# A change to a kernel

A Trainium2 kernel in raw Bass. Each change is traced through the code before it is run; then its result is given, and at the end why.

## The inputs

From the reference program:

~~~python
D_MODEL = 1024
BATCH = 1
SEQ = 1024
DEPTH = 1
SB_HEADS = 8
SB_HEAD_DIM = 64
SB_WIDTH = SB_HEADS * SB_HEAD_DIM
Q_BLOCK = 128
ML_HEADS = 4
ML_HEAD_DIM = 128
ML_WIDTH = ML_HEADS * ML_HEAD_DIM
ML_CHUNK = 64
CONV_WIDTH = 4
N_BRANCH = 2
SPLIT_SIZES = (SB_WIDTH, SB_WIDTH, SB_WIDTH, SB_WIDTH,
               ML_WIDTH, ML_WIDTH, ML_WIDTH, ML_WIDTH, ML_WIDTH,
               ML_HEADS, ML_HEADS, D_MODEL, D_MODEL)
IN_COLS = 4 * SB_WIDTH + 5 * ML_WIDTH + 2 * ML_HEADS + N_BRANCH * D_MODEL
F_GATE_OFFSET = 4 * SB_WIDTH + 5 * ML_WIDTH + ML_HEADS
DEEPNORM_ALPHA = (2.0 * DEPTH) ** 0.25
DEEPNORM_BETA = (8.0 * DEPTH) ** -0.25
LN_EPS = 1e-5
kernel_name = "hybrid_stickbreak_mlstm_deepnorm_adaln"
_drawn_inputs = setup_inputs
def setup_inputs(seed: int = 0) -> dict:
    key = jax.random.key(seed)
    ks = jax.random.split(key, 14)
    D = D_MODEL
    nrm = lambda k, shape: jax.random.normal(k, shape, jnp.float32)
    x = nrm(ks[0], (BATCH, SEQ, D))
    c = nrm(ks[1], (BATCH, D))
    w_ada = nrm(ks[2], (DEPTH, D, 3 * D)) * (0.1 * D ** -0.5)
    b_ada = 0.01 * nrm(ks[3], (DEPTH, 3 * D))
    w_in = nrm(ks[4], (DEPTH, D, IN_COLS)) * D ** -0.5
    b_in = 0.02 * nrm(ks[5], (DEPTH, IN_COLS))
    b_in = b_in.at[:, F_GATE_OFFSET:F_GATE_OFFSET + ML_HEADS].add(
        jnp.linspace(3.0, 6.0, ML_HEADS, dtype=jnp.float32))
    conv_w = nrm(ks[6], (DEPTH, CONV_WIDTH, 2 * ML_WIDTH)) * CONV_WIDTH ** -0.5
    conv_b = 0.02 * nrm(ks[7], (DEPTH, 2 * ML_WIDTH))
    ml_norm_g = 1.0 + 0.02 * nrm(ks[8], (DEPTH, ML_WIDTH))
    w_sb_proj = nrm(ks[9], (DEPTH, SB_WIDTH, D)) * (SB_WIDTH ** -0.5 * DEEPNORM_BETA)
    w_ml_proj = nrm(ks[10], (DEPTH, ML_WIDTH, D)) * (ML_WIDTH ** -0.5 * DEEPNORM_BETA)
    w_out = nrm(ks[11], (DEPTH, D, D)) * (D ** -0.5 * DEEPNORM_BETA)
    ln_g = 1.0 + 0.02 * nrm(ks[12], (DEPTH, D))
    ln_b = 0.02 * nrm(ks[13], (DEPTH, D))
    return {"x": x, "c": c, "w_ada": w_ada, "b_ada": b_ada, "w_in": w_in, "b_in": b_in,
            "conv_w": conv_w, "conv_b": conv_b, "ml_norm_g": ml_norm_g,
            "w_sb_proj": w_sb_proj, "w_ml_proj": w_ml_proj, "w_out": w_out,
            "ln_g": ln_g, "ln_b": ln_b}
def setup_inputs(seed=0):
    import zlib
    import numpy as np
    out = dict(_drawn_inputs(seed))
    spreads = {}
    factors = {'b_ada': 8.0, 'conv_b': 8.0, 'ml_norm_g': 8.0, 'ln_g': 2.89, 'ln_b': 2.747}
    for name, (base, spread) in spreads.items():
        noise = np.random.default_rng([zlib.crc32(name.encode()), seed]).standard_normal(out[name].shape)
        drawn = base * np.exp(spread * noise) if base else spread * noise
        out[name] = __import__('jax').numpy.asarray(drawn.astype(out[name].dtype))
    for name, factor in factors.items():
        out[name] = (out[name] * factor).astype(out[name].dtype)
    return out
~~~

## The kernel

This version passes the check below. Parts that the changes do not touch are left out, as marked.

~~~python
from contextlib import ExitStack
import concourse.bass as bass
from concourse import mybir
ALU = mybir.AluOpType
ACT = mybir.ActivationFunctionType
F32 = mybir.dt.float32
F32R = mybir.dt.float32r
P = 128
D = 1024
S = 1024
KT = D // P
HALF = 512
# ... lines 13 to 15 left out
NC = S // P
# ... lines 17 to 36 left out
JOB_MM = 3 * KT * 2
PRO_JOBS = 5
JOBS = ["mlk", "mlq", "mlv", "mlo", "mlz", "sbq", "sbk", "sbv", "sbz"]
JOBS_LAST = JOBS[:5] + ["gml0", "gsb0", "gsb1", "gsb2"]
NJ = len(JOBS)
# ... lines 42 to 52 left out
SLOTS = [(tb, part) for tb in range(NC) for part in range(1 if tb < 4 else 2)]
NS = len(SLOTS)
def keys(s):
# ... lines 56 to 58 left out
    return (0, HALF) if part else (HALF, (tb + 1) * P)
def n_keys(s):
    lo, hi = keys(s)
    return hi - lo
def diagonal(s):
    return SLOTS[s][1] == 0
def continues(s):
    return SLOTS[s][1] == 1
def closes(s):
    return s + 1 == NS or not continues(s + 1)
def caps(s):
    return sum(2 if diagonal(x) and n_keys(x) > P else 1 for x in range(s))
NCAP = caps(NS)
PRE = 48
PRO_K = 3
# ... lines 74 to 92 stand in the diff
             (JOB_MM * 5 + 4, 2, "z_cap", 0, 0), (JOB_MM * 5 + 20, 2, "z_log", 0, 0),
             (JOB_MM * 5 + 32, 2, "z_sum", 0, 0), (JOB_MM * 6 + 1, 2, "z_exp", 0, 0),
             (JOB_MM * 6 + 12, 2, "z_mul", 0, 0)]
    for j in range(n):
        found += [(JOB_MM * j + 24, 0, "evac", j, 0), (JOB_MM * (j + 1), 0, "evac", j, 1)]
    for c in range(2, 2 * n + 2):
        j, odd = divmod(c - 3, 2)
        found.append((JOB_MM * j + 36 + 12 * odd, 1, "split", c, 0))
    return [e[2:] for e in sorted(found) if lo < e[0] <= hi]
# ... lines 102 to 117 left out
def build_kernel(nc, x, c, w_ada, b_ada, w_in, b_in, conv_w, conv_b, ml_norm_g, w_sb_proj, w_ml_proj, w_out,
# ... lines 119 to 130 left out
    with ExitStack() as ctx:
# ... lines 132 to 135 left out
        bank = [ctx.enter_context(nc.psum_tensor(f"bank{n}", [P, HALF], F32)) for n in range(8)]
        proj_ps, z_ps, y_ps, misc_ps = bank[0:2], bank[2:4], bank[4], bank[5:8]
# ... lines 138 to 146 left out
        ident = sb("ident", [P, P])
# ... lines 148 to 154 left out
        earlier = lt("earlier", [P, P])
        barred = lt("barred", [P, P])
        sel_all = lt("sel_all", [P, NH, P])
        tok = lt("tok", [P, NC, 4, NH])
        dec = lt("dec", [P, NC, NH])
        bm = lt("bm", [P, S])
        sig = lt("sig", [P, S])
        inner = ExitStack()
        it = lambda name, shape, dt=F32: sb(name, shape, dt, inner)
        qH, qL = it("qH", [P, S], F32R), it("qL", [P, S], F32R)
        kH, kL = it("kH", [P, S], F32R), it("kL", [P, S], F32R)
        v_tok = it("v_tok", [P, NC, P])
# ... lines 167 to 173 stand in the diff
        m_vraw = it("m_vraw", [P, S])
        m_gate = it("m_gate", [P, S])
        m_ktok = it("m_ktok", [P, NC, P])
        m_vtok = it("m_vtok", [P, NC, P + 1])
        m_num = it("m_num", [P, NC, P + 1])
        m_w = it("m_w", [P, NC, P])
        m_state = it("m_state", [P, P + 1])
        m_s = it("m_s", [P, P])
        m_tmp = it("m_tmp", [P, P + 1])
        h_tok = it("h_tok", [P, 4, NC])
        h_dec = it("h_dec", [P, NC])
        h_col = it("h_col", [P, 56])
        stat = it("stat", [P, NC, 6])
        mv = it("mv", [P, NC, 2])
# ... lines 188 to 207 left out
        after = ExitStack()
        at = lambda name, shape, dt=F32: sb(name, shape, dt, after)
# ... lines 210 to 239 left out
        m_filled = [sem(f"misc_filled{n}") for n in range(2)]
        m_drained = [sem(f"misc_drained{n}") for n in range(2)]
        bm_made, bm_out, bm_in = sem("bm_made"), sem("bm_out"), sem("bm_in")
        dec_filled, dec_drained = sem("dec_filled"), sem("dec_drained")
# ... lines 244 to 247 left out
        z_done, ex_done, ez_capped = two("z_done"), two("ex_done"), two("ez_capped")
        ln_done, rem_done = two("ln_done"), two("rem_done")
        scan_done, a_done = two("scan_done"), two("a_done")
        at_filled, at_out, pv_done = two("at_filled"), two("at_out"), two("pv_done")
        y_staged, y_stored = sem("y_staged"), sem("y_stored")
        pair_split, h_cols = sem("pair_split"), sem("h_cols_done")
        conv_acc, conv_done, conv_pad = sem("conv_acc"), sem("conv_done"), sem("conv_pad")
        conv_exp, conv_cap, conv_log, conv_sig = sem("conv_exp"), sem("conv_cap"), sem("conv_log"), sem("conv_sig")
        w_sum, w_exp = sem("w_sum"), sem("w_exp")
# ... lines 257 to 273 left out
        pro_ps = [[y_ps[0:2 * NH, :], misc_ps[2][0:2 * NH, :]],
                  [proj_ps[half][:] for half in range(2)], [z_ps[half][:] for half in range(2)]]
        ada_ps = misc_ps[0]
        gate_ps = [y_ps, misc_ps[2]]
        out_ps = [proj_ps, misc_ps[0:2], z_ps]
        F_V, F_MK, F_MV, F_CHUNK, F_HN = 0, 1, 2, 3, 19
        def m_count(n, i, k):
            return i * M_PER[n] + (M_PRO[n] + k)
        def job(i, j):
# ... lines 283 to 288 stand in the diff
            return sigm if n == 0 or n > KT else yT[:, n - 1]
        wo_buffer = [raw[:, n // 2, (n % 2) * HALF:(n % 2 + 1) * HALF] for n in range(4)] + [
            w_raw[:, merge_slot(KT - 1, q)].rearrange("p k c -> p (k c)") for q in (1, 2, 3)]
        def conv_buffer(k):
            return (m_num[:, :, 0:P], sig[:].rearrange("p (c t) -> p c t", t=P))[k]
        def halves(h):
            return slice(h * HALF, (h + 1) * HALF)
# ... lines 296 to 301 left out
        def _(sp):
# ... lines 303 to 307 left out
            for row, src in rows:
                src = src.rearrange("(t p) -> t p", p=P)
                sp.dma_start(prm[row:row + src.shape[0], :], src).then_inc(params_in, 16)
# ... lines 311 to 395 left out
        def _(pool):
# ... lines 397 to 455 left out
        def _(pe):
# ... lines 457 to 462 left out
            def project(i, lo, hi, base_job=None, other_banks=0):
                for n in range(lo, hi):
                    j, r = divmod(n, JOB_MM)
                    half, r = divmod(r, JOB_MM // 2)
                    k, term = divmod(r, 3)
                    number = job(i, j) if base_job is None else base_job + j
                    first = chunk(i, 2 * j) if base_job is None else 2 * (base_job + j)
                    slot0 = (2 * PRO_JOBS + 2 * j if base_job is None else first) % 3
                    if half == 0 and term == 0 and k % 4 == 0:
                        pe.wait_ge(wL_done, first + (k // 4 + 1))
                    if r == 0:
                        pe.wait_ge(drained[half], number - other_banks)
                    if r == 0 and number == J_GATES + 1:
                        pe.wait_ge(at_out[half], NH * NS)
                    slot = (slot0 + k // 4) % 3
                    w = (wL if term == 2 else wH)[:, slot, k % 4]
                    a = (hL if term == 1 else hH)[:, k, halves(half)]
                    ins = t.matmul(banks(number)[half][:], w, a, start=(r == 0), stop=(r == JOB_MM // 2 - 1))
                    if r == JOB_MM // 2 - 1:
                        ins.then_inc(filled[half], 1)
                    elif half == 1 and r == 11:
                        ins.then_inc(w_first_used, 1)
            pe.wait_ge(consts, 5)
            pe.wait_ge(params_in, 16 * 7)
            t.transpose(misc_ps[0][:, 0:P], prm[:], ident[:]).then_inc(m_filled[0], 1)
            def ada_columns(d):
                pe.wait_ge(ada_summed, d + 1)
                pe.wait_ge(m_drained[0], d + 1)
                for what in range(2):
                    ins = t.matmul(ada_ps[:, what:what + 1], a_acc[:, d % 2, 0, what], ones[:, 0:1],
                                   start=True, stop=True)
                ins.then_inc(ada_done, 1)
            def turn_x(d):
                pe.wait_ge(x_cols_in[d], 16)
                for n in range(2):
                    if n == 0:
                        pe.wait_ge(mod_done, 2 * d + 2)
                    elif d:
                        pe.wait_ge(m_drained[n], d)
                    for q in range(4):
                        ins = t.transpose(misc_ps[n][:, q * P:(q + 1) * P], x_rows[:, 4 * n + q, d * P:(d + 1) * P],
                                          ident[:])
                    ins.then_inc(m_filled[n], 1)
            def tile_of(k, first, last):
# ... lines 507 to 509 left out
                for n in range(first, last):
                    w = [z[:, PRO_K * (k // 4) + n, k % 4, 0:P if n else 2 * NH] for z in (w_proH, w_proL)]
                    for half in range(2):
                        ins = split_product(pro_ps[n][half], w, (hH[:, k, halves(half)], hL[:, k, halves(half)]),
                                            k, KT)
                        if k == KT - 1:
                            ins.then_inc(filled[half], 1)
            def gate_columns():
                pe.wait_ge(q_exp, 3)
                for n in range(2):
                    pe.wait_ge(m_drained[n], M_PRO[n] - 1)
                    for q in range(4):
                        cc = 4 * n + q
                        ins = t.transpose(misc_ps[n][:, q * P:(q + 1) * P], r_q[:, cc * P:(cc + 1) * P], ident[:])
                    ins.then_inc(m_filled[n], 1)
                for h in range(NH):
                    ins = t.matmul(misc_ps[2][:, h * NC:(h + 1) * NC], sel_all[32:64, h, :],
                                   r_q[32:64, P - 1:S:P], start=True, stop=True)
                ins.then_inc(dec_filled, 1)
# ... lines 529 to 539 left out
            for n in range(PRO_K, PRO_JOBS):
                project(0, 0, JOB_MM, base_job=n, other_banks=1 if n == PRO_K else 0)
            gate_columns()
            def transposes(bank_no, srcs):
                for q, src in enumerate(srcs):
                    ins = t.transpose(misc_ps[bank_no][:, q * P:(q + 1) * P], src, ident[:])
                ins.then_inc(m_filled[bank_no], 1)
            def scores(i, s):
# ... lines 548 to 572 stand in the diff
                lo, hi = keys(s)
                tt = slice((tb % 4) * P, (tb % 4 + 1) * P)
                if SLOTS[s] == (4, 0):
                    pe.wait_ge(y_staged, i * 2 + 1)
                n = (hi - lo) // P
                for b in range(n):
                    j = lo // P + b
                    for h in range(2):
# ... lines 581 to 587 stand in the diff
            def mlstm_first(i, s):
                if s >= 4:
                    cc = s - 4
# ... lines 591 to 597 stand in the diff
                    if cc == 0:
                        pe.wait_ge(state_zero, i + 1)
                    t.matmul(misc_ps[1][:, 0:P + 1], m_ktok[:, cc], m_vtok[:, cc], start=True, stop=True)\
                        .then_inc(m_filled[1], 1)
# ... lines 602 to 609 stand in the diff
            def mlstm_third(i, s):
                if s == 0:
                    for n in range(2):
                        pe.wait_ge(m_drained[n], m_count(n, i, F_V))
                        if n == 0:
                            pe.wait_ge(drained[1], job(i, -2) + 1)
                        transposes(n, [next_v[:, cc * P:(cc + 1) * P] for cc in range(4 * n, 4 * n + 4)])
                if s == 2:
                    for n in range(2):
                        pe.wait_ge(m_drained[n], m_count(n, i, F_MK))
                        if n == 0:
                            pe.wait_ge(conv_done, i * 2 + 1)
                        transposes(n, [m_k[:, cc * P:(cc + 1) * P] for cc in range(4 * n, 4 * n + 4)])
                if s == 3:
                    for n in range(2):
                        pe.wait_ge(m_drained[n], m_count(n, i, F_MV))
                        if n == 0:
# ... lines 627 to 651 stand in the diff
                for n in range(2):
                    pe.wait_ge(hn_done, i * NC + 4 * n + 4)
                    pe.wait_ge(m_drained[n], m_count(n, i, F_HN))
                    transposes(n, [m_num[:, cc, 0:P] for cc in range(4 * n, 4 * n + 4)])
            for i in range(NH):
                iteration(i, i == NH - 1)
            for n in range(J_GATES + 1, J_MERGE):
                project(0, 0, JOB_MM, base_job=n, other_banks=1)
            def merge_tile(m, u, first):
                for r in range(1 if first else 0, 3):
                    kt = NH if r else KT
                    for half in range(2):
                        pe.wait_ge(drained[half], merge_job(m, r) - 1)
                        for k in range(kt):
# ... lines 666 to 672 left out
                            ins = split_product(banks(merge_job(m, r))[half][:],
                                                (wH[:, slot, k % 4], wL[:, slot, k % 4]), [z[:, k, halves(half)] for z in a], k, kt)
                            if r == 0 and half == 1 and k == 3:
                                ins.then_inc(w_first_used, 1)
                        ins.then_inc(filled[half], 1)
# ... lines 678 to 684 left out
            pe.wait_ge(dec_drained, 1)
            for n in range(2):
                t.matmul(gate_ps[n][:], ones[:], g_acc[:, halves(n)], start=True, stop=True).then_inc(gate_filled, 1)
            def out_product(n, half, k):
                y = [z[n % Y_BUFS][:, k] for z in (yH, yL)]
                ins = split_product(out_ps[n % 3][half][:], y, (hH[:, k, halves(half)], hL[:, k, halves(half)]), k, KT)
                if k == KT - 1:
                    ins.then_inc(filled[half], 1)
            for half in range(2):
                pe.wait_ge(drained[half], J_OUT - 1)
                pe.wait_ge(m_drained[half], m_count(half, NH, 0))
# ... lines 696 to 711 left out
        def _(act):
# ... lines 713 to 715 left out
            a.activation(small[:, 0:KT], cols[:, ROW_C:ROW_C + KT], ACT.Exp, scale=-1.0).then_inc(c_exp, 1)
# ... lines 717 to 735 left out
            def shifted(d):
# ... lines 737 to 739 left out
                for n in range(2):
                    act.wait_ge(m_filled[n], d + 2 - n)
                    a.activation(h_raw[:, d % 2, halves(n)], misc_ps[n][:], ACT.Identity, scale=mod[:, 1, d:d + 1],
                                 bias=mod[:, 0, d:d + 1]).then_inc(m_drained[n], 1)
                for n in range(2):
                    act.wait_ge(m_drained[n], d + 2 - n)
                a.activation(hH[:, d], h_raw[:, d % 2], ACT.Copy).then_inc(hH_done, 1)
# ... lines 747 to 766 left out
            for n in range(PRO_JOBS):
# ... lines 768 to 783 left out
                if n == 2:
                    act.wait_ge(rows_in, 16 * 8)
                    a.activation(r_e[:], r_f[:], ACT.Exp, scale=-1.0).then_inc(f_ln, 1)
                    act.wait_ge(f_ln, 1)
                    a.activation(r_e[:], r_e[:], ACT.Ln, bias=1.0).then_inc(f_ln, 1)
                if n == 3:
                    for q in range(1, 4):
                        r = slice(32 * q, 32 * q + 32)
                        act.wait_ge(q_rows, q)
                        a.activation(r_q[r, :], r_q[r, :], ACT.Exp).then_inc(q_exp, 1)
            def odds(i, s):
# ... lines 795 to 802 stand in the diff
                for h in range(2):
                    act.wait_ge(ez_capped[h], i * NCAP + caps(s + 1))
                    if s > 1:
                        act.wait_ge(a_done[h], i * NS + s - 1)
                    a.activation(rem[s % 2][h][:, 0:w], ez[s % 2][h][:, 0:w], ACT.Ln, bias=1.0).then_inc(ln_done[h], 1)
                for h in range(2):
# ... lines 809 to 820 stand in the diff
                act.dma_start(dst[:, halves(tc)], y_stage[:]).then_inc(y_stored, 16)
            def gate_exp(dst, half, number, row):
                act.wait_ge(filled[half], number + 1)
                a.activation(dst[:, halves(half)], banks(number)[half][:], ACT.Exp, bias=ncols[:, row:row + 1],
                             scale=-1.0).then_inc(drained[half], 1)
            def gate_job(m):
# ... lines 827 to 831 left out
            def tasks(i, lo, hi, last):
                for what, n, half in events(lo, hi):
                    if what == "split":
                        cc = n
                        j3, odd = divmod(cc - 3, 2)
# ... lines 837 to 849 left out
                    if what == "z_exp":
                        act.wait_ge(z_sum, i + 1)
                        a.activation(sig[:], sig[:], ACT.Exp, scale=-1.0).then_inc(sig_done, 1)
# ... lines 853 to 856 left out
                    if name[0] == "g":
                        if half == 0:
                            act.wait_ge(pair_split, i * 4 + 4)
                            act.wait_ge(sig_used, i * 2 + 1)
                            act.wait_ge(m_filled[1], m_count(1, i, F_V) + 1)
# ... lines 862 to 871 left out
                    elif name == "mlo":
                        act.wait_ge(filled[half], number + 1)
                        if half == 0:
                            act.wait_ge(m_drained[1], m_count(1, i, 0))
# ... lines 876 to 883 left out
                    else:
                        if half == 0:
                            act.wait_ge(pair_split, i * 4 + 4)
                            if name == "sbv":
                                act.wait_ge(m_filled[1], m_count(1, i, F_V) + 1)
# ... lines 889 to 891 left out
            def conv_exps(i, k):
                act.wait_ge(conv_acc, i * 4 + 2 * k + 2)
                if k:
                    act.wait_ge(sig_used, i * 2 + 1)
                a.activation(conv_buffer(k), by_chunk((m_k, m_q)[k][:]), ACT.Exp, scale=-1.0).then_inc(conv_exp, 1)
            def conv_sigmoid(i, k):
                act.wait_ge(conv_cap, i * 2 + k + 1)
                e = conv_buffer(k)
                a.activation(e, e, ACT.Ln, bias=1.0).then_inc(conv_log, 1)
                act.wait_ge(conv_log, i * 2 + k + 1)
                a.activation(e, e, ACT.Exp, scale=-1.0).then_inc(conv_sig, 1)
            def token_major(i, bank_fill, dst):
                for n in range(2):
# ... lines 905 to 933 stand in the diff
                act.wait_ge(sig_log, i * 2 + 1)
# ... lines 935 to 965 stand in the diff
                    split_high(g % 3, 16 * (g // 3 + 1), (filled[1], J_GATES))
                    act.wait_ge(sig_used, 2 * NH)
                    gate_job(GATE_0)
                for n in range(2):
                    act.wait_ge(m_drained[n], m_count(n, i, F_HN) + 1)
                dst = yml_dram[i] if isinstance(i, int) else yml_dram[bass.ds(i, 1)].rearrange("a p s -> (a p) s")
                act.dma_start(dst, m_w[:].rearrange("p a b -> p (a b)")).then_inc(yml_stored, 16)
            for i in range(NH):
                iteration(i, i == NH - 1)
            def gate_sigmoid(n):
# ... lines 976 to 979 left out
                a.activation(z[:], z[:], ACT.Exp, scale=-1.0).then_inc(g_done, 1)
            def branch_high(n):
                act.wait_ge(y_in[n % 2], 16 * (n // 2 + 1))
                a.activation(ybH[n // NH][:, n % NH], stage[:, n % 2], ACT.Copy).then_inc(yb_H, 1)
# ... lines 984 to 1018 left out
            def w_out_high(lo, hi):
                for n in range(lo, hi):
# ... lines 1021 to 1023 left out
                    a.activation(hH[:, n // 2, halves(n % 2)], wo_buffer[n % 7], ACT.Copy).then_inc(woH_done, 1)
            def y_high_first(n, rows):
                a.activation(yH[n][:, rows], yT[:, rows, n * P:(n + 1) * P], ACT.Copy).then_inc(yH_first, 1)
            def y_high(n):
                if n >= Y_BUFS:
                    act.wait_ge(filled[1], J_OUT + n - Y_BUFS + 1)
                a.activation(yH[n % Y_BUFS][:], yT[:, :, n * P:(n + 1) * P], ACT.Copy).then_inc(yH_done, 1)
# ... lines 1031 to 1056 left out
        def _(dve):
# ... lines 1058 to 1060 left out
            dve.wait_ge(m_filled[0], 1)
            link(v.tensor_copy(cols[:], misc_ps[0][:, 0:P]))
            link(v.tensor_scalar(cols[:, 0:4], cols[:, 0:4], SB_SCALE, None, ALU.mult))
            v.tensor_scalar(ncols[:], cols[:], -1.0, None, ALU.mult).then_inc(m_drained[0], 1)
            dve.wait_ge(m_drained[0], 1)
# ... lines 1066 to 1071 left out
            def ada_rows(d):
# ... lines 1073 to 1075 left out
                for k in range(KT):
                    acc, row = a_acc[:, d % 2, k % 2], a_raw[:, d % A_BUFS, k]
# ... lines 1078 to 1131 left out
            def row_columns():
# ... lines 1133 to 1143 left out
                ends = by(bm[r, :])[:, :, P - 1:P].to_broadcast((32, NC, P))
# ... lines 1145 to 1194 left out
            def split_pair(i):
                dve.wait_ge(drained[1], job(i, -3) + 1)
                for n, (src, hi, lo) in enumerate(((next_k, kH, kL), (next_q, qH, qL))):
                    v.tensor_copy(hi[:], src[:]).then_inc(pair_split, 1)
                    dve.wait_ge(pair_split, i * 4 + (2 * n + 1))
                    v.tensor_tensor(lo[:], src[:], hi[:], ALU.subtract).then_inc(pair_split, 1)
            def cap_odds(i, s):
                w = n_keys(s)
                for h in range(2):
                    e = ez[s % 2][h]
                    dve.wait_ge(ex_done[h], i * NS + s + 1)
# ... lines 1206 to 1212 left out
            def stick_left(i, s):
                w = n_keys(s)
                for h in range(2):
                    r = rem[s % 2][h]
                    dve.wait_ge(rem_done[h], i * NS + s + 1)
                    if continues(s):
                        dve.wait_ge(scan_done[h], i * NS + s)
# ... lines 1220 to 1223 left out
            def gate_y(i, tc):
                for h in range(2):
                    dve.wait_ge(pv_done[h], i * NS + (4 if tc == 0 else NS))
                dve.wait_ge(y_stored, i * 32 + (credit + 16 * tc))
                v.tensor_tensor(y_stage[:], y_ps[:], g_cur[:, halves(tc)], ALU.mult).then_inc(y_staged, 1)
            def tasks(i, lo, hi, last):
                for what, n, half in events(lo, hi):
                    if what == "split":
                        scale = SB_SCALE if (not last and n // 2 < NJ and JOBS[n // 2] == "sbq") else 1.0
                        split_low((2 * PRO_JOBS + n) % 3, chunk(i, n) + 1, scale)
                        continue
                    if what == "o_cap":
                        for h in range(2):
                            dve.wait_ge(drained[h], job(i, 3) + 1)
                        v.tensor_scalar(m_gate[:], m_gate[:], EXP_CAP, None, ALU.min).then_inc(o_capped, 1)
                    elif what == "z_cap":
                        cap_sig(i * 2 + 1)
                    elif what == "z_sum":
                        dve.wait_ge(sig_log, i * 2 + 2)
                        dve.wait_ge(o_log, i + 1)
                        v.tensor_tensor(sig[:], sig[:], m_gate[:], ALU.add).then_inc(z_sum, 1)
                    elif what == "z_mul":
                        dve.wait_ge(drained[1], job(i, 4) + 1)
                        dve.wait_ge(sig_done, i * 2 + 2)
                        v.tensor_tensor(m_gate[:], sig[:], m_vraw[:], ALU.mult).then_inc(sig_used, 1)
                        dve.wait_ge(sig_used, i * 2 + 2)
                        dve.sem_inc(m_gate_done, 1)
# ... lines 1251 to 1253 left out
            def pair_gate(i):
                dve.wait_ge(sig_done, i * 2 + 1)
                v.tensor_tensor(g_cur[:], next_g[:], sig[:], ALU.mult).then_inc(sig_used, 1)
                dve.wait_ge(sig_used, i * 2 + 1)
            def conv_sum(i, k):
                which, half = ("k", "q")[k // 2], k % 2
                dst = (m_k, m_q)[k // 2][:, halves(half)]
                tap = lambda j: h_col[:, H_TAP[which] + j:H_TAP[which] + j + 1]
                src = lambda j: conv_in[:, half * HALF + j:half * HALF + j + HALF]
                dve.wait_ge(drained[half], job(i, k // 2) + 1)
                link(v.tensor_scalar(dst, src(3), tap(3), h_col[:, H_CB[which]:H_CB[which] + 1], ALU.mult, ALU.add))
                for j in (2, 1):
                    link(v.scalar_tensor_tensor(out=dst, in0=src(j), scalar=tap(j), in1=dst, op0=ALU.mult,
                                                op1=ALU.add))
                v.scalar_tensor_tensor(out=dst, in0=src(0), scalar=tap(0), in1=dst, op0=ALU.mult, op1=ALU.add)\
                    .then_inc(conv_acc, 1)
            def conv_bound(i, k):
                dve.wait_ge(conv_exp, i * 2 + k + 1)
                v.tensor_scalar(conv_buffer(k), conv_buffer(k), EXP_CAP, None, ALU.min).then_inc(conv_cap, 1)
            def conv_silu(i, k):
                dst = (m_k, m_q)[k][:].rearrange("p (c t) -> p c t", t=P)
                dve.wait_ge(conv_sig, i * 2 + k + 1)
                v.scalar_tensor_tensor(out=dst, in0=conv_buffer(k), scalar=ML_SCALE if k else 1.0, in1=dst,
                                       op0=ALU.mult, op1=ALU.mult).then_inc(conv_done, 1)
            def chunk_weights(i):
                dve.wait_ge(bm_in, i * 16 + 16)
                u = h_tok[:, 0, :].unsqueeze(2).to_broadcast((P, NC, P))
                link(v.tensor_tensor(m_w[:], m_w[:], u, ALU.add))
                v.scalar_tensor_tensor(out=m_w[:], in0=m_w[:], scalar=0.0,
                                       in1=barred[:].unsqueeze(1).to_broadcast((P, NC, P)),
                                       op0=ALU.min, op1=ALU.add).then_inc(w_sum, 1)
            def weighted_keys(i):
                for n in range(2):
                    dve.wait_ge(m_filled[n], m_count(n, i, F_MK) + 1)
                    w = h_tok[:, 3, 4 * n:4 * n + 4].unsqueeze(2).to_broadcast((P, 4, P))
                    v.tensor_tensor(m_ktok[:, 4 * n:4 * n + 4], misc_ps[n][:].rearrange("p (a b) -> p a b", a=4), w,
                                    ALU.mult).then_inc(m_drained[n], 1)
            def chunk_scores(i, cc):
                dve.wait_ge(m_filled[0], m_count(0, i, F_CHUNK + 2 * cc) + 1)
                if cc == 0:
                    dve.wait_ge(w_exp, i + 1)
                v.tensor_tensor(m_s[:], misc_ps[0][:, 0:P], m_w[:, cc], ALU.mult).then_inc(m_drained[0], 1)
                dve.wait_ge(m_filled[1], m_count(1, i, F_CHUNK + 2 * cc) + 2)
# ... lines 1297 to 1308 stand in the diff
                if cc:
                    aggregate(cc - 1)
                dve.wait_ge(m_drained[0], m_count(0, i, F_CHUNK + 2 * cc) + 2)
                link.mark(v.bn_stats(stat[:, cc], m_num[:, cc, 0:P]))
            def newton(y, var, tmp):
                link(v.tensor_tensor(tmp, y, y, ALU.mult))
# ... lines 1315 to 1317 left out
            def norm_head(i):
# ... lines 1319 to 1321 left out
                aggregate(NC - 1)
# ... lines 1323 to 1330 left out
                for cc in range(NC):
                    v.tensor_scalar(m_num[:, cc, 0:P], m_num[:, cc, 0:P], mv[:, cc, 0:1], rr[:, cc:cc + 1],
                                    ALU.subtract, ALU.mult).then_inc(hn_done, 1)
            def gate_head(i):
                for n in range(2):
                    dve.wait_ge(m_gate_done, i + 1)
                    dve.wait_ge(m_filled[n], m_count(n, i, F_HN) + 1)
                    v.scalar_tensor_tensor(out=m_w[:, 4 * n:4 * n + 4].rearrange("p a b -> p (a b)"),
                                           in0=misc_ps[n][:], scalar=h_col[:, H_NG:H_NG + 1],
                                           in1=m_gate[:, halves(n)], op0=ALU.mult, op1=ALU.mult)\
# ... lines 1341 to 1365 stand in the diff
                tasks(i, -1, 24, last)
# ... lines 1367 to 1393 stand in the diff
                        split_low(g % 3, g + 1)
                gate_head(i)
            for i in range(NH):
                link.enter(0, 0)
                iteration(i, i == NH - 1)
                link.base, link.k = link.base + link.k, 0
# ... lines 1400 to 1432 left out
            def merge_tile(m, u, first, last):
# ... lines 1434 to 1442 left out
                row = lambda half: yT[:, bass.ds(m, 1), halves(half)].rearrange("p a s -> p (a s)")
# ... lines 1444 to 1454 left out
                for half in range(2):
# ... lines 1456 to 1461 left out
                    v.tensor_tensor(row(half), row(half), m_prod[:], ALU.add).then_inc(yT_done, 1)
# ... lines 1463 to 1494 left out
            def norm_tile(n, last):
                q, r = n % 2, n // 2
                row, c0 = res[:, q], 8 * q
# ... lines 1498 to 1528 left out
def kernel(**inputs):
# ... lines 1530 to 1534 left out
    for name in _INS:
        a = _np.ascontiguousarray(inputs[name])
        arrays[f"in_{name}"] = a
        args.append(nc.dram_tensor(f"in_{name}", a.shape, mybir.dt.from_np(a.dtype), kind="ExternalInput").ap())
# ... lines 1539 to 1542 left out
~~~

## The check

Each version is built for the chip and then run in the instruction-level simulator with its race detector on. The run must end, and the outputs must be finite and agree with the reference within bounds. A version can fail by a data race, a semaphore race, a deadlock, NaN or inf, wrong values, a read of memory that it has not written, or a refusal by the build. The simulator fills memory that was never written with NaN and refuses most reads of bytes that still belong to an earlier tile.

## Change 1, to the kernel above

~~~diff
--- before.py
+++ after.py
@@ -74,19 +74,11 @@
 PRO_CHUNKS = 2 * PRO_K
 A_BUFS = 3
 Y_BUFS = 4
-def segments():
-    at, out = PRE, []
-    for s in range(NS):
-        sizes = (8, 8, 16) if s < 3 else (7, 6, 14)
-        row = [at]
-        for n in sizes:
-            at += n
-            row.append(at)
-        out.append(row)
-    return out, JOB_MM * NJ
-def tail():
-    at = segments()[0][-1][-1]
-    return [at, at + (JOB_MM * NJ - at) // 2, JOB_MM * NJ]
+GROUPS = [PRE, 83, 118] + [148 + 26 * n for n in range(NS - 1)]
+JOBS_END = JOB_MM * 9
+def stretch(g):
+    lo, hi = (GROUPS + [JOBS_END])[g:g + 2]
+    return lo, lo + (hi - lo) // 4, lo + (hi - lo) // 2, hi
 def events(lo, hi):
     n = NJ
     found = [(JOB_MM * 4 + 4, 2, "o_cap", 0, 0), (JOB_MM * 4 + 15, 2, "o_log", 0, 0),
@@ -167,7 +159,7 @@
         g_cur = it("g_cur", [P, S])
         ez = [[it(f"ez{b}{h}", [P, HALF]) for h in range(2)] for b in range(2)]
         rem = [[it(f"rem{b}{h}", [P, HALF]) for h in range(2)] for b in range(2)]
-        at_sb = [it(f"at{h}", [P, HALF]) for h in range(2)]
+        at_sb = [[it(f"at{b}{h}", [P, HALF]) for h in range(2)] for b in range(2)]
         y_stage = it("y_stage", [P, HALF])
         conv_in = it("conv_in", [P, 4 + S])
         m_q, m_k = it("m_q", [P, S]), it("m_k", [P, S])
@@ -283,6 +275,7 @@
             return i * NJ + (PRO_JOBS + j)
         def chunk(i, c_):
             return i * 2 * NJ + (2 * PRO_JOBS + c_)
+        turned_ps = [misc_ps[2], z_ps[1]]
         def banks(number):
             return z_ps if number > J_GATES and (number - J_GATES) % 2 else proj_ps
         def gate_buffer(n):
@@ -548,25 +541,31 @@
                 tb = SLOTS[s][0]
                 lo, hi = keys(s)
                 tt, kk = slice(tb * P, (tb + 1) * P), slice(lo, hi)
+                if s == 0:
+                    pe.wait_ge(pair_split, i * 4 + 4)
                 for h in range(2):
                     r = slice(64 * h, 64 * h + 64)
-                    if s > 1:
-                        pe.wait_ge(at_out[h], i * NS + s - 1)
-                    elif s > 0:
+                    if h and s != 1:
+                        if i or s:
+                            pe.wait_ge(at_out[h], i * NS + max(s - 1, 0))
+                    elif i or s:
                         pe.wait_ge(ex_done[h], i * NS + s)
-                    elif h == 0:
-                        pe.wait_ge(pair_split, i * 4 + 4)
                     ps = z_ps[h][:, 0:hi - lo]
                     t.matmul(ps, qH[r, tt], kH[r, kk], start=True, stop=False)
                     t.matmul(ps, qH[r, tt], kL[r, kk], start=False, stop=False)
                     t.matmul(ps, qL[r, tt], kH[r, kk], start=False, stop=True).then_inc(z_done[h], 1)
             def turn_weights(i, s):
-                for h in range(2):
-                    if s + 1 < NS:
-                        pe.wait_ge(ex_done[h], i * NS + s + 2)
+                for h in (1, 0):
+                    if h:
+                        pe.wait_ge(ex_done[h], i * NS + min(s + 2, NS))
+                    elif i or s:
+                        pe.wait_ge(at_out[h], i * NS + s)
+                    else:
+                        pe.wait_ge(dec_drained, 1)
                     pe.wait_ge(a_done[h], i * NS + s + 1)
                     for b in range(n_keys(s) // P):
-                        ins = t.transpose(z_ps[h][:, b * P:(b + 1) * P], ez[s % 2][h][:, b * P:(b + 1) * P], ident[:])
+                        ins = t.transpose(turned_ps[h][:, b * P:(b + 1) * P], ez[s % 2][h][:, b * P:(b + 1) * P],
+                                          ident[:])
                     ins.then_inc(at_filled[h], 1)
             def weighted_values(i, s):
                 tb = SLOTS[s][0]
@@ -581,7 +580,7 @@
                         if b == 0:
                             pe.wait_ge(at_out[h], i * NS + s + 1)
                         ins = t.matmul(y_ps[64 * h:64 * h + 64, tt], v_tok[:, j, 64 * h:64 * h + 64],
-                                       at_sb[h][:, b * P:(b + 1) * P], start=b == 0 and not continues(s),
+                                       at_sb[s % 2][h][:, b * P:(b + 1) * P], start=b == 0 and not continues(s),
                                        stop=b == n - 1 and closes(s), skip_group_check=True)
                         if b == n - 1:
                             ins.then_inc(pv_done[h], 1)
@@ -591,7 +590,7 @@
                     tt = slice(cc * P, (cc + 1) * P)
                     if cc == 0:
                         pe.wait_ge(conv_done, i * 2 + 2)
-                    pe.wait_ge(m_drained[0], m_count(0, i, F_CHUNK + 2 * cc))
+                    pe.wait_ge(m_drained[0], m_count(0, i, F_CHUNK + 2 * cc) - (1 if cc else 0))
                     t.matmul(misc_ps[0][:, 0:P], m_k[:, tt], m_q[:, tt], start=True, stop=True)\
                         .then_inc(m_filled[0], 1)
                     pe.wait_ge(m_drained[1], m_count(1, i, F_CHUNK + 2 * cc))
@@ -602,8 +601,8 @@
                     t.matmul(misc_ps[1][:, 2 * P:3 * P + 1], m_q[:, tt], m_state[:], start=True, stop=True)\
                         .then_inc(m_filled[1], 1)
             def mlstm_second(i, s):
-                if s >= 4:
-                    cc = s - 4
+                if s >= 5:
+                    cc = s - 5
                     pe.wait_ge(m_drained[0], m_count(0, i, F_CHUNK + 2 * cc) + 1)
                     t.matmul(misc_ps[0][:, 2 * P:3 * P + 1], m_s[:], m_vtok[:, cc], start=True, stop=True)\
                         .then_inc(m_filled[0], 1)
@@ -627,25 +626,20 @@
                             pe.wait_ge(drained[1], job(i, 2) + 1)
                         transposes(n, [m_vraw[:, cc * P:(cc + 1) * P] for cc in range(4 * n, 4 * n + 4)])
             def iteration(i, last):
-                segs, _ = segments()
                 project(i, 0, PRE)
-                for s in range(NS):
-                    start, _, middle, end = segs[s]
-                    mlstm_first(i, s)
-                    if s > 1:
-                        weighted_values(i, s - 2)
-                    scores(i, s)
-                    project(i, start, middle)
-                    if s > 0:
-                        turn_weights(i, s - 1)
-                    mlstm_second(i, s)
-                    mlstm_third(i, s)
-                    project(i, middle, end)
-                weighted_values(i, NS - 2)
-                ends = tail()
-                project(i, ends[0], ends[1])
-                turn_weights(i, NS - 1)
-                project(i, ends[1], ends[2])
+                for g in range(NS + 2):
+                    if g >= 2:
+                        turn_weights(i, g - 2)
+                    if g >= 3:
+                        weighted_values(i, g - 3)
+                    if g <= NS:
+                        mlstm_second(i, g)
+                    if g < NS:
+                        mlstm_first(i, g)
+                        scores(i, g)
+                        mlstm_third(i, g)
+                    lo, _, _, hi = stretch(g)
+                    project(i, lo, hi)
                 weighted_values(i, NS - 1)
                 if last:
                     project(0, 0, JOB_MM, base_job=J_GATES)
@@ -795,8 +789,6 @@
                 w = n_keys(s)
                 for h in range(2):
                     act.wait_ge(z_done[h], i * NS + s + 1)
-                    if s > 1:
-                        act.wait_ge(at_filled[h], i * NS + s - 1)
                     a.activation(ez[s % 2][h][:, 0:w], z_ps[h][:, 0:w], ACT.Exp).then_inc(ex_done[h], 1)
             def remainders(i, s):
                 w = n_keys(s)
@@ -809,12 +801,13 @@
                     r = rem[s % 2][h][:, 0:w]
                     act.wait_ge(ln_done[h], i * NS + s + 1)
                     a.activation(r, r, ACT.Exp, scale=-1.0).then_inc(rem_done[h], 1)
-            def turned(i, s, h):
+            def turned(i, s):
                 w = n_keys(s)
-                act.wait_ge(at_filled[h], i * NS + s + 1)
-                if s > 0:
-                    act.wait_ge(pv_done[h], i * NS + s)
-                a.activation(at_sb[h][:, 0:w], z_ps[h][:, 0:w], ACT.Copy).then_inc(at_out[h], 1)
+                for h in (1, 0):
+                    act.wait_ge(at_filled[h], i * NS + s + 1)
+                    if i * NS + s > 1:
+                        act.wait_ge(pv_done[h], i * NS + s - 1)
+                    a.activation(at_sb[s % 2][h][:, 0:w], turned_ps[h][:, 0:w], ACT.Copy).then_inc(at_out[h], 1)
             def store_y(i, tc):
                 act.wait_ge(y_staged, i * 2 + tc + 1)
                 dst = ysb_dram[i] if isinstance(i, int) else ysb_dram[bass.ds(i, 1)].rearrange("a p s -> (a p) s")
@@ -905,29 +898,12 @@
                     act.wait_ge(m_filled[n], m_count(n, i, bank_fill) + 1)
                     a.activation(dst[:, 4 * n:4 * n + 4, 0:P], misc_ps[n][:].rearrange("p (a b) -> p a b", a=4),
                                  ACT.Copy).then_inc(m_drained[n], 1)
-            def place0(i, s):
-                if s == 6:
-                    store_y(i, 0)
             def load_forget_row(i):
                 row = bm_dram[i:i + 1, :] if isinstance(i, int) else bm_dram[bass.ds(i, 1), :]
                 act.wait_ge(bm_out, 16)
                 act.wait_ge(yml_stored, i * 16 + 16)
                 act.dma_start(m_w[:].rearrange("p c t -> p (c t)"), row.broadcast_to((P, S))).then_inc(bm_in, 16)
-            def place1(i, s):
-                if s == 0:
-                    load_forget_row(i)
-                    token_major(i, F_V, v_tok)
-            def place2(i, s):
-                if s == 0:
-                    conv_exps(i, 0)
-                if s == 1:
-                    conv_sigmoid(i, 0)
-                    act.wait_ge(w_sum, i + 1)
-                    a.activation(m_w[:], m_w[:], ACT.Exp).then_inc(w_exp, 1)
-                if s == 3:
-                    token_major(i, F_MV, m_vtok)
             def iteration(i, last):
-                segs, _ = segments()
                 act.wait_ge(sig_capped, i * 2 + 1)
                 a.activation(sig[:], sig[:], ACT.Ln, bias=1.0).then_inc(sig_log, 1)
                 tasks(i, -1, 24, last)
@@ -935,31 +911,40 @@
                 a.activation(sig[:], sig[:], ACT.Exp, scale=-1.0).then_inc(sig_done, 1)
                 tasks(i, 24, PRE, last)
                 for s in range(NS):
-                    p0, p1, p2, p3 = segs[s]
+                    p0, p1, p2, p3 = stretch(s)
+                    if s >= 2:
+                        turned(i, s - 2)
                     odds(i, s)
+                    if s == 2:
+                        conv_exps(i, 1)
                     if s == 3:
-                        conv_exps(i, 1)
+                        token_major(i, F_MV, m_vtok)
                     tasks(i, p0, p1, last)
-                    place0(i, s)
                     remainders(i, s)
-                    if s == 3:
+                    if s == 0:
+                        load_forget_row(i)
+                        token_major(i, F_V, v_tok)
+                    if s == 2:
                         conv_sigmoid(i, 1)
+                    if s == 7:
+                        store_y(i, 0)
                     tasks(i, p1, p2, last)
-                    if s > 0:
-                        turned(i, s - 1, 0)
-                        turned(i, s - 1, 1)
-                    place1(i, s)
-                    place2(i, s)
+                    if s == 0:
+                        conv_exps(i, 0)
+                    if s == 2:
+                        act.wait_ge(w_sum, i + 1)
+                        a.activation(m_w[:], m_w[:], ACT.Exp).then_inc(w_exp, 1)
                     tasks(i, p2, p3, last)
-                ends = tail()
-                tasks(i, ends[0], ends[1], last)
-                turned(i, NS - 1, 0)
-                turned(i, NS - 1, 1)
+                    if s == 0:
+                        conv_sigmoid(i, 0)
+                turned(i, NS - 2)
                 act.wait_ge(var_done, i + 1)
                 a.activation(small[:, 24:32], small[:, 16:24], ACT.Ln, bias=EPS).then_inc(rstd_ln, 1)
                 act.wait_ge(rstd_ln, i + 1)
                 a.activation(small[:, 24:32], small[:, 24:32], ACT.Exp, scale=-0.5).then_inc(rstd_exp, 1)
-                tasks(i, ends[1], ends[2], last)
+                tasks(i, GROUPS[NS], GROUPS[NS + 1], last)
+                turned(i, NS - 1)
+                tasks(i, GROUPS[NS + 1], JOBS_END, last)
                 store_y(i, 1)
                 if last:
                     g = C_GATES + 2
@@ -1297,12 +1282,12 @@
                 v.scalar_tensor_tensor(out=m_state[:], in0=m_state[:], scalar=h_dec[:, cc:cc + 1],
                                        in1=misc_ps[1][:, 0:P + 1], op0=ALU.mult, op1=ALU.add)\
                     .then_inc(m_drained[1], 1)
+                v.tensor_scalar(m_tmp[:], misc_ps[1][:, 2 * P:3 * P + 1], h_tok[:, 1, cc:cc + 1], None, ALU.mult)\
+                    .then_inc(m_drained[1], 1)
             def aggregate(cc):
                 link.mark(v.bn_aggr(mv[:, cc], stat[:, cc]))
             def chunk_values(i, cc):
-                dve.wait_ge(m_filled[0], m_count(0, i, F_CHUNK + 2 * cc) + 2)
-                v.tensor_scalar(m_tmp[:], misc_ps[1][:, 2 * P:3 * P + 1], h_tok[:, 1, cc:cc + 1], None, ALU.mult)\
-                    .then_inc(m_drained[1], 1)
+                dve.wait_ge(m_filled[0], m_count(0, i, F_CHUNK + 2 * cc) + (2 if cc == NC - 1 else 3))
                 dve.wait_ge(m_drained[1], m_count(1, i, F_CHUNK + 2 * cc) + 2)
                 v.tensor_tensor(m_num[:, cc], misc_ps[0][:, 2 * P:3 * P + 1], m_tmp[:], ALU.add)\
                     .then_inc(m_drained[0], 1)
@@ -1341,25 +1326,7 @@
                         .then_inc(m_drained[n], 1)
                 for n in range(2):
                     dve.wait_ge(m_drained[n], m_count(n, i, F_HN) + 1)
-            def place0(i, s):
-                if s >= 4:
-                    chunk_scores(i, s - 4)
-            def place1(i, s):
-                if s == 0:
-                    conv_sum(i, 1)
-                if s == 1:
-                    conv_bound(i, 0)
-            def place2(i, s):
-                if s == 0:
-                    pair_gate(i)
-                if s == 1:
-                    chunk_weights(i)
-                    conv_sum(i, 2)
-                if s == 2:
-                    conv_sum(i, 3)
-                    weighted_keys(i)
             def iteration(i, last):
-                segs, end = segments()
                 split_pair(i)
                 cap_sig(i * 2)
                 head_columns(i, last)
@@ -1367,27 +1334,37 @@
                 conv_sum(i, 0)
                 tasks(i, 24, PRE, last)
                 for s in range(NS):
-                    p0, p1, p2, p3 = segs[s]
-                    place0(i, s)
+                    p0, p1, p2, p3 = stretch(s)
+                    if s >= 5:
+                        chunk_values(i, s - 5)
+                    if s >= 4:
+                        chunk_scores(i, s - 4)
                     cap_odds(i, s)
+                    if s == 1:
+                        conv_silu(i, 0)
                     if s == 2:
-                        conv_silu(i, 0)
-                    if s == 3:
                         conv_bound(i, 1)
-                    if s == 5:
+                    if s == 6:
                         gate_y(i, 0)
                     tasks(i, p0, p1, last)
                     stick_left(i, s)
-                    if s == 3:
+                    tasks(i, p1, p2, last)
+                    if s == 0:
+                        conv_sum(i, 1)
+                        pair_gate(i)
+                        conv_bound(i, 0)
+                    if s == 1:
+                        chunk_weights(i)
+                        conv_sum(i, 3)
+                    if s == 2:
+                        weighted_keys(i)
                         conv_silu(i, 1)
-                    if s >= 4:
-                        chunk_values(i, s - 4)
-                    tasks(i, p1, p2, last)
-                    place1(i, s)
-                    place2(i, s)
                     tasks(i, p2, p3, last)
+                    if s == 0:
+                        conv_sum(i, 2)
+                chunk_values(i, NC - 1)
                 norm_head(i)
-                tasks(i, segs[-1][3], end, last)
+                tasks(i, GROUPS[NS], JOBS_END, last)
                 gate_y(i, 1)
                 if last:
                     for g in range(C_GATES + 2, C_GATES + 5):
~~~

### Trace

1. Hunks in order.
- `segments`/`tail` become `GROUPS`, `JOBS_END`, `stretch`: new job boundaries.
- `at_sb` becomes `[s % 2][h]`: 4 KiB more per partition.
- `turned_ps = [misc_ps[2], z_ps[1]]`: head 0's transposes leave `z_ps[0]`.
- `scores`, `turn_weights`: waits on `ex_done`, `at_out`, `dec_drained` change. `weighted_values` reads the new buffer.
- `mlstm_first` relaxes its `m_drained[0]` wait by one; `mlstm_second` moves one group later.
- PE `iteration`: loop over g = 0..13, turning slot g-2, valuing slot g-3.
- ACT: `odds` loses its `at_filled` wait; `turned` runs two slots late; helper calls move.
- DVE: the `m_tmp` write moves into `chunk_scores`; `chunk_values` waits for one more fill; calls move.

2. Stretches. `SLOTS` has 4 + 8 = 12 entries, so NS = 12. `GROUPS` is 48, 83, 118, 148, 174, ..., 408, 14 entries, with 432 appended. `stretch(0)` = 48, 56, 65, 83; `stretch(3)` = 148..174; `stretch(11)` = 356..382; `stretch(12)` = 382..408; `stretch(13)` = 408..432 = 48·9. All matmuls are issued once and no index runs over.

3. Does dropping the `at_filled` wait in `odds` expose `ez`? `odds(2)` overwrites `ez[0]`, which `turn_weights(0)` reads. ACT now runs `turned(i, 0)` first, and that executes `act.wait_ge(at_filled[h], i * NS + s + 1)` for both heads. Across heads, `turned` of slots 10 and 11 precedes the next `odds(0)`. The old wait is subsumed.

4. `at_sb`: `turned(s)` waits `pv_done >= i*NS + s - 1`, so `weighted_values(s-2)`, the last reader of that buffer, has finished. At i = 1, s = 0 the value is 11, slot 10 of the previous head; NS is even, so parity carries over. Correct.

5. `misc_ps[2]`. The first use waits `dec_drained >= 1`; later ones wait `at_out[0] >= i*NS + s`, so `turned(s-1)` on head 0 has finished. The later `gate_ps[1]` use follows `weighted_values(11)`, which waits `at_out` of the last slot. No stale reader remains there.

6. Could `mlstm_first` hit bank `misc_ps[0]` while DVE reads the numerator? For cc = 1 it waits for drain F_CHUNK+1, `chunk_scores(0)` only. But `chunk_values(0)` waits `m_filled[0]` at F_CHUNK+3, which is the fill by `mlstm_first` of chunk 1. PE's next write to the bank, `mlstm_second` for chunk 1, waits F_CHUNK+3 drains, which follow `chunk_values(0)` in DVE order. For cc = 7 no next score exists, and the wait is +2. Write and read stay apart.

7. `m_tmp`: `chunk_scores(cc)` writes it after `chunk_values(cc-1)`, which waits on its own drain before continuing. The reader waits `m_drained[1]` +2, and state plus `m_tmp` give exactly two increments. The m_s reuse is covered by the `m_filled[0]` wait, which includes the preceding `mlstm_second`.

8. Convolution and deadlock. At s = 0: `conv_sum(1)` (needs evacuation event 48), ACT `conv_exps(0)`, DVE `conv_bound(0)`, ACT `conv_sigmoid(0)`, DVE `conv_silu(0)` at s = 1. `conv_sum(2)` needs event 72, inside (65, 83]; `conv_sum(3)` needs 96, inside (91, 100]. At s = 2: `conv_exps(1)`, `conv_bound(1)`, `conv_sigmoid(1)`, `conv_silu(1)`. `mlstm_third(3)` needs event 144, inside stretch 2, and `weighted_keys` of s = 2. `gate_y(0)` at s = 6 needs `weighted_values(3)`, issued at g = 6, and `weighted_values(4)` at g = 7 waits for it. No cycle appears in the printed lines.

9. `z_ps[1]` now alternates between scores and head 1's transposes. Middle trip, g = 5: `turn_weights(3)` waits `ex_done[1] >= 5`, so `odds(4)` has read the scores. Does anything order it after `turned(2)`, the previous transposes in that bank? Yes: `scores(4)` for h = 1 waited `at_out[1] >= 3`. `scores(5)` then waits `at_out[1] >= 4`, after `turned(3)`. In general the protection for turn s comes from `scores(s+1)`.

10. Last trips, i = 0. At g = 12 `turn_weights(10)` writes `z_ps[1]`; `g < NS` is false, so no `scores(12)` runs. At g = 13 `turn_weights(11)` starts with h = 1, whose waits are `ex_done[1] >= min(13, 12)` = 12 and `a_done[1] >= 12`. Neither names `turned(10)`. On ACT, `odds(11)` and `remainders(11)` both precede `turned(10)`, so `ex_done` 12 and `a_done` 12 can be reached before ACT copies slot 10 out of `z_ps[1]`.

11. Does another PE wait between the two turns imply that copy?
- `weighted_values(9)` at g = 12 needs `at_out >= 10`, hence `turned(9)` only.
- `mlstm_second` for chunk 7 needs `chunk_scores(7)`, DVE work of s = 11.
- `project(382, 408)` begins job 8 half 0 at 384. Its `drained[0]` wait concerns job 7's event 360. Its `wL_done` waits at 384 and 396 need chunks 16 and 17, events 336 and 372. All are inside ACT's s ≤ 11 tasks, ahead of `turned(10)`. Half 1 begins at 408, in the next stretch.
- `weighted_values(10)`, which does wait `at_out >= 11`, comes after `turn_weights(11)`.
- The head 0 `at_out[0]` wait of 11 comes after h = 1's transposes have been issued.

So nothing orders ACT's read of `z_ps[1]` in `turned(10)` before PE's write in `turn_weights(11)`. Slots 10 and 11 are (7, 0) and (7, 1), each 512 keys, so the two accesses cover the same whole bank. The Trainium skill's PSUM page says TensorE and ScalarE on one bank and quadrant at once collide without arbitration, and its architecture overview says engines synchronise only through semaphores.

12. Remaining: `scores(i+1, 0)` waits `at_out[1] >= 12(i+1)`, closing the head boundary. The SBUF total cannot be formed because declarations are omitted.

13. Ranking: the missing order at the tail of every head is the only fault found, first met at the end of head 0. The 26 intervening matmuls may give ACT time in practice, but no wait makes that an order. The forecast is a reported data race on `bank[3]` between `turned(10)` and `turn_weights(11)`.

Verdict before the run: it fails with a data race (chance of passing: 6 in 100).

### Result

The version failed with a data race.

~~~text
PsumBankConflict: PSUM bank conflict (core 0): PE WRITE(bank3) and the earlier Activation READ(bank3) both use PSUM bank 3, partitions 0-31, and nothing orders them: the earlier instruction is Activation instruction #198 and engine PE is only synchronized with Activation instructions through #197.
Prior Instruction I-6578 : ACT Activation wait:S[pv_done1]>=9 out=[dt.float32@at01_set:[[512, 128], [1, 512]]] in=[dt.float32@bank3_set:[[512, 128], [1, 512]], 0, 1, 0] func=ActivationFunctionType.Copy  update:S[at_out1]++1
Current Instruction I-1887 :  PE Matmult wait:S[a_done1]>=12 out=[dt.float32@bank3_set:[[512, 128], [1, 128]]] in=[dt.float32@ident_set:[[128, 128], [1, 128]], dt.float32@ez11_set:[[512, 128], [1, 128]]] start_tensor_calc=True stop_tensor_calc=True is_transpose=True tile_size=(128, 128) tile_position=(0, 0) 
~~~

## Trying a fix

Steps 10 and 11 of the trace found this fault. The ACT copy that waits `pv_done1` >= 9 is `turned(0, 10)`, reading bank3, `z_ps[1]`. The PE transpose that waits `a_done1` >= 12 is head 1's in `turn_weights(0, 11)`. It needs an `at_out[1]` wait for 11.

~~~diff
--- before.py
+++ after.py
@@ -559,4 +559,6 @@
                     if h:
                         pe.wait_ge(ex_done[h], i * NS + min(s + 2, NS))
+                        if s + 1 == NS:
+                            pe.wait_ge(at_out[h], i * NS + s)
                     elif i or s:
                         pe.wait_ge(at_out[h], i * NS + s)
~~~

At slot 11 PE now waits for `turned(i, 10)` before it writes `z_ps[1]`; earlier slots keep their order through `scores`. ACT reaches that copy after tasks up to 382, using fills and `pv_done` counts already issued by g = 12, so no cycle should form. The next `at_out[1]` increment follows the new wait. No space is added. The remaining risk is a second fault in the moved convolution, chunk or job events, partly resting on left-out lines. Chance of passing: 82 in 100.

The patched version passed the check.

The run confirms that the new wait closes the order at slot 11 and that no second fault follows in any head; the patched version was not run on a chip. The patch cures the fault and undoes no line. At slot 11 the older `ex_done[1]` wait is now redundant, since ACT issues `odds(11)` before `turned(10)`.

## Why change 1 failed

The rule is the one that step 11 takes from the Trainium skill's PSUM page: two engines on one bank and quadrant need an order. Before the change, `weighted_values(i, NS - 2)` stood ahead of `turn_weights(i, NS - 1)`, and its wait for `at_out[h]` gave it. The page says that colliding reads mostly return wrong data, so a chip would be exposed whenever the accesses overlap (not run).

The trace in hindsight. The forecast was right, by the right cause. Steps 10 and 11 decided it, and their numbers recount correctly.

Step 13 counts "the 26 intervening matmuls", but 26 counts only the projections. `weighted_values(9)` adds 4 blocks for 2 heads, 8, and `mlstm_second` adds 1, so 35 matmuls intervene, besides head 0's 4 transposes. The finding does not depend on it.

Step 9's general rule does not hold for turn 0: `scores(1)` waits `ex_done[1]` for h = 1. In a later head the protection there is the `at_out[1]` wait of `scores(i, 0)` that step 12 names.

The failing run settled the missing order at the end of head 0. The patched version ran every head and passed.

To carry over. When a bank's reuse is protected only through another step's wait, here `scores(s + 1)` for `turn_weights(s)`, check the last trips, where that step is no longer issued, and see whether the reordered loop still places another wait before the write.
